# A change to a kernel

A Trainium2 kernel in raw Bass for eight cores. Each change is traced through the code before it is run; then its result is given, and at the end why.

## The inputs

From the reference program:

~~~python
D_MODEL = 1024
BATCH = 1
SEQ = 1024
DEPTH = 1
D_MIX = D_MODEL
D_ATTN = D_MIX // 2
D_CONV = D_MIX - D_ATTN
HEAD_DIM = 64
N_HEADS = D_ATTN // HEAD_DIM
CONV_GROUP = 64
N_CONV_GROUPS = D_CONV // CONV_GROUP
DILATED_CONFIGS = ((128, 1), (512, 4), (2048, 16))
BAND_BLOCK = 128
CONV_WIDTH = 3
FFN_CONV_WIDTH = 3
D_FF = 2816
EPS = 1e-6
kernel_name = "hybrid_dilated_attn_shortconv_convffn"
_drawn_inputs = setup_inputs
def setup_inputs(seed: int = 0) -> dict:
    key = jax.random.key(seed)
    ks = jax.random.split(key, 12)
    f32 = jnp.float32
    n = jax.random.normal
    d_in = 3 * D_ATTN + 3 * D_CONV
    return {
        "x": n(ks[0], (BATCH, SEQ, D_MODEL), f32),
        "norm1_g": 1.0 + 0.02 * n(ks[1], (DEPTH, D_MODEL), f32),
        "w_in": n(ks[2], (DEPTH, D_MODEL, d_in), f32) * D_MODEL ** -0.5,
        "mix_conv_w": n(ks[3], (DEPTH, CONV_WIDTH, D_CONV), f32) * CONV_WIDTH ** -0.5,
        "attn_out_g": 1.0 + 0.02 * n(ks[4], (DEPTH, D_ATTN), f32),
        "conv_out_g": 1.0 + 0.02 * n(ks[5], (DEPTH, D_CONV), f32),
        "w_out": n(ks[6], (DEPTH, D_MIX, D_MODEL), f32) * D_MIX ** -0.5,
        "norm2_g": 1.0 + 0.02 * n(ks[7], (DEPTH, D_MODEL), f32),
        "ffn_up": n(ks[8], (DEPTH, D_MODEL, 2 * D_FF), f32) * D_MODEL ** -0.5,
        "ffn_conv_w": n(ks[9], (DEPTH, FFN_CONV_WIDTH, 2 * D_FF), f32) * FFN_CONV_WIDTH ** -0.5,
        "ffn_down": n(ks[10], (DEPTH, D_FF, D_MODEL), f32) * D_FF ** -0.5,
        "final_norm_g": 1.0 + 0.02 * n(ks[11], (D_MODEL,), f32),
    }
def setup_inputs(seed=0):
    import zlib
    import numpy as np
    out = dict(_drawn_inputs(seed))
    spreads = {}
    factors = {'attn_out_g': 5.34, 'conv_out_g': 5.09, 'norm2_g': 5.042, 'final_norm_g': 2.83}
    for name, (base, spread) in spreads.items():
        noise = np.random.default_rng([zlib.crc32(name.encode()), seed]).standard_normal(out[name].shape)
        drawn = base * np.exp(spread * noise) if base else spread * noise
        out[name] = __import__('jax').numpy.asarray(drawn.astype(out[name].dtype))
    for name, factor in factors.items():
        out[name] = (out[name] * factor).astype(out[name].dtype)
    return out
~~~

## The kernel

This version passes the check below. Parts that the changes do not touch are left out, as marked.

~~~python
from contextlib import ExitStack
import concourse.bass as bass
from concourse import mybir
F32 = mybir.dt.float32
F32R = mybir.dt.float32r
ALU = mybir.AluOpType
ACT = mybir.ActivationFunctionType
P = 128
CORES = 8
EPS = 1e-6
MASKED = -1e30
HALO = 2
OWN = P + HALO
WIDE = OWN + HALO
HD = 64
B_FREE = 6
B_EARLY, B_LATE = 15, 6
B_RING = B_EARLY + B_LATE
X_RING, WV_RING, WK_RING, PROB_RING, A_RING, WD_RING = 3, 3, 2, 3, 4, 4
OUT_EARLY = 5
PLAIN = 2
DOWN_LAG = 4
SPLIT_LAG = 1
HALO_AT = 2
FIRST = 256
WARM_UP = 8
def score_units(NJ):
    units = list(range(2 * NJ))
    return units[:HALO_AT] + ["halo"] + units[HALO_AT:]
def mixer_steps(NJ):
    steps = [("ss",), ("K", 0, 0), ("rT",), ("K", 0, 1), ("p", "q", 0)]
    for j in range(1, NJ):
        if j == NJ - 1:
            steps.append(("p", "q", j))
        steps += [("K", j, 0), ("K", j, 1)]
        if j < NJ - 1:
            steps.append(("p", "q", j))
    units = score_units(NJ)
    fills = [[("p", what, j)] for j in range(NJ) for what in "cub"]
    for j in range(NJ - 1):
        fills[3 * j + 4].append(("cst", j))
    extra = len(fills) - len(units)
    done, values_of = set(), None
    for n, unit in enumerate(units):
        if n < extra:
            steps += fills.pop(0)
        if n >= 2:
            steps += [("tp", units[n - 2], 0), ("tp", units[n - 2], 1)]
            done.add(units[n - 2])
        steps.append(("qk", unit))
        steps += fills.pop(0) + [("soft", unit)]
        if values_of is not None and ("as", values_of) not in steps:
            steps.append(("as", values_of))
        pair = 0 if values_of is None else values_of + 1
        if {"halo", 2 * pair, 2 * pair + 1} <= done:
            steps.append(("pv", pair))
            values_of = pair
    steps += [("tp", units[-2], 0), ("cst", NJ - 1)]
    if ("as", values_of) not in steps:
        steps.append(("as", values_of))
    steps.append(("tp", units[-2], 1))
    early = [("outA", d) for d in range(OUT_EARLY)]
    return (steps + early[:2] + [("tp", units[-1], 0), ("tp", units[-1], 1)] + early[2:3]
            + [("pv", NJ - 1)] + early[3:4] + [("as", NJ - 1)] + early[4:])
def out_steps(KT):
    steps = [("outB", d) for d in range(OUT_EARLY)]
    return steps + [("out", d) for d in range(OUT_EARLY, KT)] + [("up", 0, "g"), ("st2",), ("up", 0, "v")]
def mlp_steps(NI):
    steps = []
    for i in range(1, NI):
        steps += [("up", i, "g"), ("up", i, "v")]
        if i >= DOWN_LAG:
            steps.append(("down", i - DOWN_LAG))
        if i == DOWN_LAG:
            steps.append(("residual",))
    return steps + [("down", i) for i in range(NI - DOWN_LAG, NI)]
def ring_use(s):
    if s[0] in ("outB", "out"):
        return ("out", s[1])
    return s if s[0] in ("K", "p", "cst", "up") else None
def ring_banks(uses):
    first_out = next(n for n, use in enumerate(uses) if use[0] == "out")
    last = {2: -3, 3: -2, 4: -1}
    plan = {}
    for n, use in enumerate(uses):
        if n == first_out:
            last.update({0: n - 0.5, 1: n - 0.25})
        bank = min(last, key=lambda b: last[b])
        before = last[bank]
        plan[use] = (bank, before if before >= 0 and before == int(before) else None)
        last[bank] = n
    return plan
def build_program(nc, xt, xo, wv, wk, wa, wb, wd, params_d, gf, bias_d, half_log_d, halo_bias_d, out):
    KT, _, S = xt.shape
    D = KT * P
    NT = S // P
    HALF = S // 2
    DA = wv.shape[2]
    NJ = DA // P
    NI = wd.shape[0]
    OWN0 = S - OWN
    WIDE0 = S - WIDE
    mix_steps, proj_steps, ffn_steps = mixer_steps(NJ), out_steps(KT), mlp_steps(NI)
    steps = mix_steps + proj_steps + ffn_steps
    uses = [use for use in map(ring_use, steps) if use]
    number = {use: n for n, use in enumerate(uses)}
    banks_of = ring_banks(uses)
# ... lines 108 to 114 left out
    UNITS, HEADS = len(units), 2 * NJ
    HALO_ROWS, HALO_LOW = HEADS * HALO, 32
    ctx = ExitStack()
    with ctx:
        def sb(name, shape, dt=F32, scope=ctx):
            return scope.enter_context(nc.sbuf_tensor(name, shape, dt))
        def sem(name):
            return ctx.enter_context(nc.semaphore(name))
# ... lines 123 to 125 left out
        NPAR = 2 * KT + 5 * NJ + 3 * 2 * NI
# ... lines 127 to 139 left out
        mix = sb("mix", [P, KT, OWN])
        final_ss = sb("final_ss", [P, 4])
        V = sb("V", [P, NT, DA])
        with ExitStack() as mixer:
# ... lines 144 to 187 left out
        a_hi = sb("a_hi", [P, NI, P], F32R)
        a_lo = sb("a_lo", [P, NI, P], F32R)
# ... lines 190 to 194 left out
        result = sb("result", [P, D])
        wd_raw = sb("wd_raw", [P, WD_RING, D])
        wd_hi = sb("wd_hi", [P, WD_RING, D], F32R)
        wd_lo = sb("wd_lo", [P, WD_RING, D], F32R)
        def b_slot(n):
            slot = n % B_RING
            return b_early[:, B_EARLY - 1 - slot] if slot < B_EARLY else b_late[:, slot - B_EARLY]
        score = ctx.enter_context(nc.psum_tensor("score", [P, S], F32))
        rest = [ctx.enter_context(nc.psum_tensor(f"bank{n}", [P, 512], F32)) for n in range(2, 8)]
# ... lines 204 to 206 left out
        down_banks = [banks[6], banks[7]]
# ... lines 208 to 236 left out
        wd_hi_made, wd_made = sem("wd_hi_made"), sem("wd_made")
        silu_done, a_made, a_hi_made, a_lo_made = (sem(n) for n in ("silu_done", "a_made", "a_hi_made", "a_lo_made"))
        down_done, down_full = sem("down_done"), sem("down_full")
        final_squared, final_first, final_scaled, final_rstd, result_ready, second_ready = (
            sem(n) for n in ("final_squared", "final_first", "final_scaled", "final_rstd", "result_ready", "second_ready"))
        act_chain, dve_chain = sem("act_chain"), sem("dve_chain")
        stored = sem("stored")
        def half(t, n):
            return t[:, n * HALF:(n + 1) * HALF]
        def own(h):
            return slice(HD, P) if h % 2 else slice(0, HD)
        def opposite(h):
            return own(h + 1)
        def v_bank_free(eng, bank):
            eng.wait_ge(v_by_dve if bank % 2 else v_by_act, bank // 2 + 1)
        first_row, whole = [slice(0, FIRST), slice(FIRST, S)], [slice(0, S)]
        def pieces(k):
            return k + 2
        sum_hi, sum_lo = (sum_parts[:, k % X_RING, :] for k in (KT - 3, KT - 2))
        def x_load(k, part):
            if k == 0:
                return x_first[first_row.index(part)], 16
            return x_in[k % X_RING], 16 * (k // X_RING + (k % X_RING > 0))
        block = ctx.enter_context(nc.Block())
        @block.sync
        def _(sp):
            def load_x(k):
                if k >= X_RING:
                    sp.wait_ge(x_squared, pieces(k - X_RING))
                    sp.wait_ge(h_made, pieces(k - X_RING))
                for part in (first_row if k == 0 else whole):
                    sp.dma_start(x_raw[:, k % X_RING, part], xt[k][:, part]).then_inc(x_load(k, part)[0], 16)
            def load_wv(k):
                if k >= WV_RING:
                    sp.wait_ge(wv_made, k - WV_RING + 1)
                sp.dma_start(wv_raw[:, k % WV_RING, :], wv[k]).then_inc(wv_in[k % WV_RING], 16)
            def load_wk(j):
                if j >= 1:
                    sp.wait_ge(wk_made, j)
                sp.dma_start(wk_raw[:], wk[j]).then_inc(wk_in, 16)
            def load_a(n):
                _, what, j = a_tiles[n]
                if n >= A_RING:
                    sp.wait_ge(ring_full, number[a_tiles[n - A_RING]] + 1)
                sp.dma_start(a_ring[:, n % A_RING], wa[a_order[what, j]]).then_inc(a_in[n % A_RING], 16)
            def load_b(n):
                if n >= B_RING:
                    sp.wait_ge(ring_full, number[b_tiles[n - B_RING]] + 1)
                sp.dma_start(b_slot(n), wb[n]).then_inc(b_in[n % B_RING], 16)
            def load_wd(i):
                if i >= WD_RING:
                    sp.wait_ge(wd_made, i - WD_RING + 1)
                sp.dma_start(wd_raw[:, i % WD_RING, :], wd[i]).then_inc(wd_in[i % WD_RING], 16)
            load_wv(0)
            sp.dma_start(params[:], params_d).then_inc(params_in, 16)
            load_x(0)
            for k in range(1, KT):
                load_wv(k)
                load_x(k)
            load_wk(0)
            sp.dma_start(x_own[:], xo).then_inc(own_in, 16)
            for n in range(A_RING):
                load_a(n)
            sp.dma_start(bias[:], bias_d).then_inc(bias_in, 16)
            sp.dma_start(half_log[:], half_log_d).then_inc(log_in, 16)
            sp.dma_start(halo_prob[:], halo_bias_d).then_inc(halo_in, 16)
            for n in range(NJ):
                if n + 1 < NJ:
                    load_wk(n + 1)
                for m in range(n * B_FREE // NJ, (n + 1) * B_FREE // NJ):
                    load_b(m)
                load_a(A_RING + n)
            late = len(a_tiles) - A_RING - NJ
            for n in range(late):
                load_a(A_RING + NJ + n)
                if n == 0:
                    sp.wait_ge(k_split, 2 * NJ)
                for m in range(B_FREE + n * (B_EARLY - B_FREE) // late, B_FREE + (n + 1) * (B_EARLY - B_FREE) // late):
                    load_b(m)
            sp.wait_ge(score_full, UNITS)
            for n in range(B_EARLY, B_RING):
                load_b(n)
            sp.wait_ge(ring_full, number[a_tiles[-1]] + 1)
            sp.wait_ge(pv_full, NJ)
            loaded = B_RING
            for i in range(NI):
                load_wd(i)
                for n in range(loaded, min(B_RING + 2 * (i + 1), KT + 2 * NI)):
                    load_b(n)
                    loaded = n + 1
                if i == 4:
                    sp.dma_start(gf_row[:], gf.partition_broadcast(P)).then_inc(gf_in, 16)
            for hf in range(2):
                sp.wait_ge(result_ready if hf == 0 else second_ready, 1)
                sp.dma_start(half(out, hf), half(result, hf)).then_inc(stored, 16)
            sp.wait_ge(stored, 32)
        ALL_CONSTS = 8
        @block.gpsimd
        def _(pool):
            made = 0
            def const(ins):
                nonlocal made
                made += 1
                ins.then_inc(consts, 1)
                pool.wait_ge(consts, made)
            const(pool.memset(mean_all[:], 1.0 / D))
            const(pool.memset(eps[:], EPS))
            const(pool.memset(ident[:], 0.0))
            const(pool.affine_select(out=ident[:], in_=ident[:], compare_op=ALU.not_equal, fill=1.0, base=0,
                                     pattern=[[-1, P]], channel_multiplier=1))
            const(pool.memset(mean_parts[:].bitcast(F32), 1.0 / D))
            const(pool.memset(mean_group[:], 0.0))
            const(pool.memset(mean_group[0:HD, 0:HD], 1.0 / HD))
            const(pool.memset(mean_group[HD:P, HD:P], 1.0 / HD))
            assert made == ALL_CONSTS
        @block.scalar
        def _(act):
            chain = 0
            def rsqrt(dst, src, done, bias):
                nonlocal chain
                chain += 1
                act.activation(dst, src, ACT.Ln, bias=bias).then_inc(act_chain, 1)
                act.wait_ge(act_chain, chain)
                act.activation(dst, dst, ACT.Exp, scale=-0.5).then_inc(done, 1)
            def split_wk(j):
                act.wait_ge(wk_in, 16 * (j + 1))
                if j >= WK_RING:
                    act.wait_ge(ring_full, number["K", j - WK_RING, 1] + 1)
                act.activation(wk_hi[:, j % WK_RING], wk_raw[:], ACT.Copy).then_inc(wk_hi_made, 1)
            def split_wd(i):
                act.wait_ge(wd_in[i % WD_RING], 16 * (i // WD_RING + 1))
                if i >= WD_RING:
                    act.wait_ge(down_done, i - WD_RING + 1)
                act.activation(wd_hi[:, i % WD_RING], wd_raw[:, i % WD_RING], ACT.Copy).then_inc(wd_hi_made, 1)
            act.preload_act_table_set("natural_log_exp_and_others")
            for k in range(KT):
                n = k % WV_RING
                act.wait_ge(wv_in[n], 16 * (k // WV_RING + 1))
                if k >= WV_RING:
                    act.wait_ge(v_step, k - WV_RING + 1)
                act.activation(wv_hi[:, n, :], wv_raw[:, n, :], ACT.Copy).then_inc(wv_hi_made, 1)
                if k == 0:
                    act.wait_ge(params_in, 16)
                for part in (first_row if k == 0 else whole):
                    x = x_raw[:, k % X_RING, part]
                    act.wait_ge(*x_load(k, part))
                    act.activation(h_hi[:, k, part], x, ACT.Copy, scale=g1[:, k:k + 1]).then_inc(h_hi_made, 1)
                if k >= 3:
                    act.wait_ge(ss_summed, k - 2)
# ... lines 386 to 389 left out
            act.wait_ge(h_made, pieces(KT - 2))
            act.activation(sum_hi, x_sq[:, 0, :], ACT.Copy).then_inc(ss_hi_made, 1)
            for s in range(0, NT, 2):
                act.wait_ge(v_full, s + 1)
                act.activation(V[:, s, :], banks[s], ACT.Copy).then_inc(v_by_act, 1)
            def mlp_tile(s):
                _, i, what = s
                if what == "g":
                    act.wait_ge(ring_drained, number["up", i, "g"] + 1)
                    act.activation(act_z[:, i % 2, :], z["g"][:, i % 2, :], ACT.Silu).then_inc(silu_done, 1)
                    if i >= SPLIT_LAG:
                        split_wd(i - SPLIT_LAG)
                else:
                    act.wait_ge(a_made, i + 1)
                    act.activation(a_hi[:, i, :], a_full[:, i % 2, :], ACT.Copy).then_inc(a_hi_made, 1)
            for s in steps:
                use = ring_use(s)
# ... lines 407 to 410 left out
                elif s[0] == "rT":
                    act.wait_ge(rT_full, 1)
                    act.activation(rstd_col[:, :], turn[0][:, 0:NT * 32].rearrange("p (s r) -> p s r", r=32)[:, :, 0],
                                   ACT.Copy).then_inc(rstd_col_ready, 1)
                elif s[0] == "K":
                    _, j, hf = s
                    n = 2 * j + hf
                    act.wait_ge(ring_drained, number[s] + 1)
                    for h in (2 * j, 2 * j + 1):
                        staged = k_stage[own(h), n % 2, :]
                        act.activation(half(k_parts[own(h), h, :], hf), staged, ACT.Copy).then_inc(k_hi_made, 1)
                    if hf == 0 and j < NJ - 1:
                        split_wk(j + 1)
# ... lines 424 to 430 left out
                elif s[0] == "tp":
# ... lines 432 to 435 left out
                    if unit == "halo":
                        act.activation(probT[:, :, tiles, 0:HALO],
                                       t[:, 0:NT // 2 * HALO_ROWS].rearrange("p (c h t) -> p h c t", c=NT // 2, h=HEADS),
                                       ACT.Copy).then_inc(turn_drained, 1)
                    else:
                        act.activation(probT[:, unit, tiles, HALO:OWN], t.rearrange("p (c q) -> p c q", q=P),
                                       ACT.Copy).then_inc(turn_drained, 1)
                elif s[0] == "pv":
                    j = s[1]
                    act.wait_ge(pv_full, j + 1)
                    act.activation(o_sq[:, :], pv_bank[:, 0:OWN], ACT.Square).then_inc(o_squared, 1)
                elif s[0] == "as":
# ... lines 448 to 451 left out
                    rsqrt(o_r[:, :], pv_bank[:, 256:256 + OWN], o_r_ready, eps[:, 0:1])
                elif s[0] == "p" and s[1] == "q":
                    j = s[2]
                    act.wait_ge(ring_drained, number[s] + 1)
                    for h in (2 * j, 2 * j + 1):
                        for rows in (own(h), opposite(h)):
                            act.activation(q_hi[rows, h, :], q_stage[own(h), j % 2, :], ACT.Copy).then_inc(q_hi_made, 1)
                elif s[0] == "p" and s[1] == "u":
                    j = s[2]
                    act.wait_ge(ring_drained, number[s] + 1)
                    act.activation(y[:, j % 2, :], cu[:, 2:WIDE], ACT.Copy, scale=mix_w[:, 2, j:j + 1]).then_inc(y_started, 1)
                elif s[0] == "p" and s[1] == "b":
                    j = s[2]
                    act.wait_ge(ring_drained, number[s] + 1)
                    act.activation(y_sq[:, j % 2, :], y[:, j % 2, :], ACT.Square).then_inc(y_squared, 1)
                elif s[0] == "cst":
                    j = s[1]
                    act.wait_ge(ring_full, number[s] + 1)
                    if j >= 1:
                        act.wait_ge(ring_drained, number["cst", j - 1] + 1)
                    rsqrt(y_r[:, :], banks[banks_of[s][0]][:, 0:OWN], y_r_ready, eps[:, 0:1])
                elif use and use[0] == "out":
                    d = s[1]
                    act.wait_ge(ring_drained, number[use] + 1)
                    act.activation(h2[:, d, :], xm[:, d, :], ACT.Copy, scale=g2[:, d:d + 1]).then_inc(h2_ready, 1)
                    act.activation(xm_sq[:, d, :], xm[:, d, :], ACT.Square).then_inc(xm_squared, 1)
                elif s[0] == "st2":
                    act.wait_ge(st2_full, 1)
                    rsqrt(rstd2[:, :], banks[5][:, 0:OWN], rstd2_ready, eps[:, 0:1])
                elif s[0] == "up" and s != ("up", 0, "g"):
                    if s == ("up", 0, "v"):
                        mlp_tile(("up", 0, "g"))
                    mlp_tile(s)
            for i in range(NI - SPLIT_LAG, NI):
                split_wd(i)
            act.preload_act_table_set("natural_log_exp_and_others")
            for hf in range(2):
                act.wait_ge(down_full, hf + 1)
                squares = (h2, h2_norm)[hf].rearrange("p k t -> p (k t)")[:, 0:HALF]
                act.activation(squares, down_banks[hf], ACT.Square, scale=float(D) ** -0.5,
                               accum_out=final_ss[:, hf:hf + 1]).then_inc(final_squared, 1)
            act.wait_ge(final_squared, 2)
            act.wait_ge(final_first, 1)
            rsqrt(final_ss[:, 3:4], final_ss[:, 1:2], final_rstd, final_ss[:, 2:3])
            act.wait_ge(final_rstd, 1)
            act.wait_ge(final_scaled, 2)
            act.activation(half(result, 1), half(result, 1), ACT.Copy, scale=final_ss[:, 3:4]).then_inc(second_ready, 1)
        @block.vector
        def _(dve):
            chain = 0
            def link(ins):
                nonlocal chain
                chain += 1
                ins.then_inc(dve_chain, 1)
                return chain
            def split_wk(j):
                n = j % WK_RING
                dve.wait_ge(wk_hi_made, j + 1)
                dve.tensor_tensor(wk_lo[:, n], wk_raw[:], wk_hi[:, n].bitcast(F32),
                                  ALU.subtract).then_inc(wk_made, 1)
            def split_wd(i):
                n = i % WD_RING
                dve.wait_ge(wd_hi_made, i + 1)
                dve.tensor_tensor(wd_lo[:, n], wd_raw[:, n], wd_hi[:, n].bitcast(F32), ALU.subtract).then_inc(wd_made, 1)
            for k in range(KT):
                n = k % WV_RING
                dve.wait_ge(wv_hi_made, k + 1)
                dve.tensor_tensor(wv_lo[:, n, :], wv_raw[:, n, :], wv_hi[:, n, :].bitcast(F32),
                                  ALU.subtract).then_inc(wv_made, 1)
                for m, part in enumerate(first_row if k == 0 else whole):
                    dve.wait_ge(h_hi_made, m + 1 if k == 0 else pieces(k))
                    dve.scalar_tensor_tensor(out=h_lo[:, k, part], in0=x_raw[:, k % X_RING, part], scalar=g1[:, k:k + 1],
                                             in1=h_hi[:, k, part].bitcast(F32), op0=ALU.mult, op1=ALU.subtract).then_inc(h_made, 1)
                if k >= 1:
                    dve.wait_ge(x_squared, pieces(k))
                    if k >= 2:
                        dve.wait_ge(ss_summed, k - 1)
                    dve.tensor_tensor(x_sq[:, 0, :], x_sq[:, 0, :], x_sq[:, 1 + k % 2, :], ALU.add).then_inc(ss_summed, 1)
            split_wk(0)
            dve.wait_ge(ss_hi_made, 1)
            dve.tensor_tensor(sum_lo, x_sq[:, 0, :], sum_hi.bitcast(F32), ALU.subtract).then_inc(ss_split, 1)
            for s in range(1, NT, 2):
                dve.wait_ge(v_full, s + 1)
                dve.tensor_copy(V[:, s, :], banks[s]).then_inc(v_by_dve, 1)
            def mlp_tile(s):
# ... lines 537 to 539 left out
                dve.wait_ge(ring_full, number[use] + 1)
                if i == 0 and what == "g":
                    dve.wait_ge(rstd2_ready, 1)
                p = banks[banks_of[use][0]][:, 0:OWN]
                if i < PLAIN:
                    scaled = link(dve.tensor_tensor(ub[what][:, n, :], p, rstd2[:, :], ALU.mult))
                    dve.wait_ge(dve_chain, scaled)
                    p = ub[what][:, n, :]
                tile = i if what == "g" else NI + i
                zw = z[what][:, n, :]
                made = link(dve.tensor_scalar(zw, p[:, 2:OWN], ffn_w[:, 2, tile:tile + 1], None, ALU.mult))
                for tap in (1, 0):
                    dve.wait_ge(dve_chain, made)
                    ins = dve.scalar_tensor_tensor(out=zw, in0=p[:, tap:tap + P], scalar=ffn_w[:, tap, tile:tile + 1],
                                                   in1=zw, op0=ALU.mult, op1=ALU.add)
                    if tap == 1:
                        made = link(ins)
# ... lines 557 to 560 left out
                else:
                    dve.wait_ge(silu_done, i + 1)
                    dve.wait_ge(ring_drained, number[use] + 1)
                    dve.tensor_tensor(a_full[:, n, :], act_z[:, n, :], zw, ALU.mult).then_inc(a_made, 1)
                    if i >= SPLIT_LAG:
                        split_wd(i - SPLIT_LAG)
            def add_squares(d):
                dve.wait_ge(xm_squared, d + 1)
                if d >= 2:
                    dve.wait_ge(squares_summed, d - 1)
                dve.tensor_tensor(xm_sq[:, 0, :], xm_sq[:, 0, :], xm_sq[:, d, :], ALU.add).then_inc(squares_summed, 1)
            def low_part(i):
                dve.wait_ge(a_hi_made, i + 1)
                dve.tensor_tensor(a_lo[:, i, :], a_full[:, i % 2, :], a_hi[:, i, :].bitcast(F32),
                                  ALU.subtract).then_inc(a_lo_made, 1)
            for s in steps:
                use = ring_use(s)
# ... lines 578 to 595 left out
                elif s[0] == "K":
                    _, j, hf = s
                    n = 2 * j + hf
                    if n >= 2:
                        dve.wait_ge(k_hi_made, 2 * (n - 1))
                        dve.wait_ge(k_split, n - 1)
                    dve.tensor_tensor(k_stage[:, n % 2, :], p, half(rstd, hf), ALU.mult).then_inc(ring_drained, 1)
                    dve.wait_ge(ring_drained, number[s] + 1)
                    for m, h in enumerate((2 * j, 2 * j + 1)):
# ... lines 605 to 610 left out
                elif s[0] == "p":
                    _, what, j = s
                    if what == "q":
                        if j == 0:
                            dve.wait_ge(dve_chain, zeroed)
                        if j >= 2:
                            dve.wait_ge(q_hi_made, 4 * (j - 1))
                            dve.wait_ge(q_split, 2 * (j - 1))
                        dve.tensor_scalar(q_stage[:, j % 2, :], p[:, HALO:WIDE], HD ** -0.5, None, ALU.mult).then_inc(ring_drained, 1)
                        dve.wait_ge(ring_drained, number[s] + 1)
                        for m, h in enumerate((2 * j, 2 * j + 1)):
# ... lines 622 to 632 left out
                    elif what == "u":
                        dve.wait_ge(ring_drained, number["p", "c", j] + 1)
                        dve.tensor_tensor(cu[:, :], p[:, 0:WIDE], c_sb[:, :], ALU.mult).then_inc(ring_drained, 1)
                    else:
                        yj = y[:, j % 2, :]
                        dve.wait_ge(y_started, j + 1)
                        for tap in (1, 0):
                            n = link(dve.scalar_tensor_tensor(out=yj, in0=cu[:, tap:tap + OWN], scalar=mix_w[:, tap, j:j + 1],
                                                              in1=yj, op0=ALU.mult, op1=ALU.add))
                            dve.wait_ge(dve_chain, n)
                        dve.tensor_tensor(yj, p[:, HALO:WIDE], yj, ALU.mult).then_inc(ring_drained, 1)
                elif s[0] == "cst":
                    j = s[1]
                    dve.wait_ge(y_r_ready, j + 1)
                    dve.scalar_tensor_tensor(out=mix[:, NJ + j, :], in0=y[:, j % 2, :], scalar=conv_g[:, j:j + 1],
                                             in1=y_r[:, :], op0=ALU.mult, op1=ALU.mult).then_inc(ring_drained, 1)
                elif s[0] == "qk":
                    unit = s[1]
# ... lines 651 to 670 left out
                    dve.wait_ge(dve_chain, done)
                    dve.tensor_scalar(m_neg[on, n:n + 1], m_raw[on, n:n + 1], -1.0, None, ALU.mult).then_inc(logits_ready, 1)
                    if unit != "halo" and unit < HEADS - 1:
                        if unit == 0:
                            dve.wait_ge(log_in, 16)
                        dve.scalar_tensor_tensor(out=bias[:, :], in0=bias[:, :], scalar=0.5, in1=half_log[:, :], op0=ALU.mult,
                                                 op1=ALU.add).then_inc(bias_stepped, 1)
                elif s[0] == "soft":
                    unit = s[1]
                    n = place[unit]
                    rows = halo_prob[:, :] if unit == "halo" else prob[:, unit % PROB_RING, :]
                    dve.wait_ge(exps_ready, n + 1)
                    on = slice(0, HALO_ROWS) if unit == "halo" else slice(0, P)
                    done = link(dve.reciprocal(m_raw[on, n:n + 1], p_sum[on, n:n + 1]))
                    dve.wait_ge(dve_chain, done)
                    dve.tensor_scalar(rows, rows, m_raw[on, n:n + 1], None, ALU.mult).then_inc(probs_ready, 1)
                elif s[0] == "as":
                    j = s[1]
                    dve.wait_ge(o_r_ready, j + 1)
                    dve.scalar_tensor_tensor(out=mix[:, j, :], in0=pv_bank[:, 0:OWN], scalar=attn_g[:, j:j + 1],
                                             in1=o_r[:, :], op0=ALU.mult, op1=ALU.mult).then_inc(pv_drained, 1)
                elif use and use[0] == "out":
                    d = s[1]
                    dve.tensor_tensor(xm[:, d, :], p[:, 0:OWN], x_own[:, d, HALO:WIDE], ALU.add).then_inc(ring_drained, 1)
                    if d >= 2:
                        add_squares(d - 1)
                    if d == KT - 1:
                        add_squares(d)
                elif s[0] == "up" and s != ("up", 0, "g"):
                    if s == ("up", 0, "v"):
                        mlp_tile(("up", 0, "g"))
                    mlp_tile(s)
                    if s == ("up", 0, "v"):
                        for d in range(KT):
                            dve.tensor_tensor(h2_norm[:, d, :], h2[:, d, :], rstd2[:, :], ALU.mult).then_inc(h2_scaled, 1)
            low_part(NI - 1)
            for i in range(NI - SPLIT_LAG, NI):
                split_wd(i)
            dve.wait_ge(gf_in, 16)
            for hf in range(2):
                dve.wait_ge(final_squared, hf + 1)
                dve.tensor_tensor(half(result, hf), down_banks[hf], half(gf_row, hf), ALU.mult).then_inc(final_scaled, 1)
                if hf == 0:
                    dve.tensor_tensor(final_ss[:, 2:3], final_ss[:, 0:1], eps[:, 0:1], ALU.add).then_inc(final_first, 1)
            dve.wait_ge(final_scaled, 2)
            dve.wait_ge(final_rstd, 1)
            dve.tensor_scalar(half(result, 0), half(result, 0), final_ss[:, 3:4], None, ALU.mult).then_inc(result_ready, 1)
        @block.tensor
        def _(pe):
            def product(p, lhs, rhs, first, last):
                (l_hi, l_lo), (r_hi, r_lo) = lhs, rhs
                pe.matmul(p, l_hi, r_hi, start=first, stop=False)
                pe.matmul(p, l_hi, r_lo, start=False, stop=False)
                return pe.matmul(p, l_lo, r_hi, start=False, stop=last)
            pe.wait_ge(consts, 1)
            for _ in range(WARM_UP):
                pe.matmul(banks[7][:, 0:P], mean_all[:, :], mean_all[:, :], start=True, stop=True)
            early = range(FIRST // P)
            for (made, h_part), (w_made, w_part) in (((h_hi_made, h_hi), (wv_hi_made, wv_hi)), ((h_hi_made, h_hi), (wv_made, wv_lo)),
                                                     ((h_made, h_lo), (wv_made, wv_hi))):
                pe.wait_ge(made, 1)
                pe.wait_ge(w_made, 1)
                for t in early:
                    pe.matmul(banks[t], h_part[:, 0, t * P:(t + 1) * P], w_part[:, 0, :], start=h_part is h_hi and w_part is wv_hi,
                              stop=False)
            for k in range(KT):
                n = k % WV_RING
                pe.wait_ge(wv_made, k + 1)
                pe.wait_ge(h_made, pieces(k))
                for t in range(len(early) if k == 0 else 0, NT):
                    slots = slice(t * P, (t + 1) * P)
                    ins = product(banks[t], (h_hi[:, k, slots], h_lo[:, k, slots]), (wv_hi[:, n, :], wv_lo[:, n, :]),
                                  k == 0, k == KT - 1)
                    if k == KT - 1:
                        ins.then_inc(v_full, 1)
                if k < KT - 1:
                    ins.then_inc(v_step, 1)
            pe.wait_ge(consts, ALL_CONSTS)
            def free_ring(use):
                bank, before = banks_of[use]
                if before is not None:
                    pe.wait_ge(ring_drained, before + 1)
                elif bank < 2:
                    pe.wait_ge(logits_ready, UNITS)
                else:
                    v_bank_free(pe, bank)
                return banks[bank]
            def ring_tile(use, tile, rhs, ks, p, first, last):
                for k in ks:
                    if use == ("out", 0) and k >= NJ:
                        pe.wait_ge(ring_drained, number["cst", k - NJ] + 1)
                    elif use == ("out", 0):
                        pe.wait_ge(pv_drained, k + 1)
                    elif use == ("up", 0, "g"):
                        pe.wait_ge(h2_ready, k + 1)
                    elif use == ("up", PLAIN, "g"):
                        pe.wait_ge(h2_scaled, k + 1)
                    ins = pe.matmul(p, tile[:, k, :], rhs(k), start=first and k == ks[0], stop=last and k == ks[-1])
                return ins
            def a_tile(n):
                pe.wait_ge(a_in[n % A_RING], 16 * (n // A_RING + 1))
                return a_ring[:, n % A_RING]
            def b_tile(n):
                pe.wait_ge(b_in[n % B_RING], 16 * (n // B_RING + 1))
                return b_slot(n)
            def out_tile(d, ks, first, last):
                use = ("out", d)
                p = free_ring(use) if first else banks[banks_of[use][0]]
                return ring_tile(use, b_tile(d), lambda k: mix[:, k, :], ks, p[:, 0:OWN], first, last)
            EARLY = list(range(NJ, KT - 1)) + list(range(NJ - 2)) + [KT - 1, NJ - 2]
            for s in steps:
# ... lines 782 to 814 left out
                elif s[0] == "qk":
# ... lines 816 to 822 left out
                    for hf in range(2):
                        if unit == "halo":
                            for h in range(HEADS):
                                ins = pe.matmul(half(score[0:HALO_LOW + HALO_ROWS, :], hf), q_halo[:, h, :],
                                                half(k_parts[:, h, :], hf), start=h == 0, stop=h == HEADS - 1)
                        else:
                            pe.matmul(half(score, hf), q_hi[:, unit, HALO:OWN], half(k_parts[:, unit, :], hf), start=True, stop=False)
                            ins = pe.matmul(half(score, hf), q_lo[:, unit, HALO:OWN], half(k_parts[:, unit, :], hf),
                                            start=False, stop=True)
                    ins.then_inc(score_full, 1)
                elif s[0] == "tp":
# ... lines 834 to 860 left out
                elif s[0] == "as":
                    j = s[1]
                    pe.wait_ge(o_squared, j + 1)
                    pe.matmul(pv_bank[:, 256:256 + OWN], mean_group[:, :], o_sq[:, :], start=True, stop=True).then_inc(o_stat, 1)
                elif s[0] == "outA":
                    out_tile(s[1], EARLY, True, False)
                elif s[0] == "outB":
                    pe.wait_ge(pv_drained, NJ)
                    out_tile(s[1], [NJ - 1], False, True).then_inc(ring_full, 1)
                elif s[0] == "out":
                    out_tile(s[1], EARLY + [NJ - 1], True, True).then_inc(ring_full, 1)
                elif s[0] == "st2":
                    pe.wait_ge(squares_summed, KT - 1)
                    pe.wait_ge(turn_drained, len(tps))
                    pe.matmul(banks[5][:, 0:OWN], mean_all[:, :], xm_sq[:, 0, :], start=True, stop=True).then_inc(st2_full, 1)
                elif s[0] == "up":
                    _, i, what = s
                    p = free_ring(s)
                    ring_tile(s, b_tile(KT + 2 * i + "gv".index(what)), lambda k: (h2 if i < PLAIN else h2_norm)[:, k, :], range(KT),
                              p[:, 0:OWN], True, True).then_inc(ring_full, 1)
                elif s[0] == "down":
                    i = s[1]
                    n = i % WD_RING
                    pe.wait_ge(a_lo_made, i + 1)
                    pe.wait_ge(wd_made, i + 1)
                    if i == 0:
                        pe.wait_ge(turn_drained, len(tps))
                        pe.wait_ge(pv_drained, NJ)
                    for hf in range(2):
                        ins = product(down_banks[hf], (a_hi[:, i, :], a_lo[:, i, :]), (half(wd_hi[:, n, :], hf), half(wd_lo[:, n, :], hf)),
                                      i == 0, i == NI - 1)
                        if i == NI - 1:
                            ins.then_inc(down_full, 1)
                    if i < NI - 1:
                        ins.then_inc(down_done, 1)
                elif s[0] == "residual":
                    for d in range(KT):
                        at = d % 4 * P
                        pe.matmul(down_banks[d // 4][:, at:at + P], xm[:, d, HALO:OWN], ident[:, :], start=False, stop=False)
def position_tables(S, core, heads):
    import numpy as np
    key = P * (core + 1) - S + np.arange(S)[None, :]
    def tables(query):
        dist = query - key
        seen = sum(((dist >= 0) & (dist <= window) & (dist % dilation == 0)).astype(np.int64)
                   for window, dilation in ((128, 1), (512, 4), (2048, 16)))
        seen = np.where((key < 0) & (query >= 0), 0, seen)
        return dist, np.where(seen > 0, np.log(np.maximum(seen, 1)), MASKED)
    dist, logs = tables(P * core + np.arange(P)[:, None])
    first = np.where(logs > MASKED, -0.5 * dist + logs, MASKED)
    halo_dist, halo_logs = tables(P * core - HALO + np.arange(HALO)[:, None])
    halo = np.zeros((heads, HALO, S))
    for h in range(heads):
        halo[h] = np.where(halo_logs > MASKED, -2.0 ** -(h + 1) * halo_dist + halo_logs, MASKED)
    return first.astype(np.float32), (0.5 * logs).astype(np.float32), halo.reshape(heads * HALO, S).astype(np.float32)
def kernel(x, norm1_g, w_in, mix_conv_w, attn_out_g, conv_out_g, w_out, norm2_g, ffn_up, ffn_conv_w, ffn_down,
           final_norm_g):
    import numpy as np
    import concourse.bacc as bacc
    from concourse.bass_utils import run_bass_kernel_spmd
    S, D = x.shape[1:]
    DA = attn_out_g.shape[1]
    F = ffn_down.shape[1]
    KT, NJ, NI = D // P, DA // P, F // P
    def by_column(w):
        return np.ascontiguousarray(w.reshape(KT, P, -1, P).transpose(2, 1, 0, 3))
    def channels(v):
        return v.reshape(-1, P).T
    w_in, w_out, up = np.asarray(w_in)[0], np.asarray(w_out)[0], by_column(np.asarray(ffn_up)[0])
    q, k, v, b, c, u = (w_in[:, n * DA:(n + 1) * DA] for n in range(6))
    pairs = np.stack([up[:NI], up[NI:]], 1).reshape(2 * NI, P, KT, P)
    shared = {
        "wv": np.ascontiguousarray(v.reshape(KT, P, DA)),
        "wk": by_column(k),
        "wa": np.concatenate([by_column(w) for w in (q, c, u, b)]),
        "wb": np.concatenate([by_column(w_out), pairs]),
        "wd": np.ascontiguousarray(np.asarray(ffn_down)[0].reshape(NI, P, D)),
        "params": np.ascontiguousarray(np.concatenate(
            [channels(np.asarray(a)) for a in (norm1_g, norm2_g, attn_out_g, conv_out_g, mix_conv_w, ffn_conv_w)], 1)),
# ... lines 940 to 943 left out
    for core in range(CORES):
# ... lines 945 to 947 left out
        maps.append({"xt": turned, "xo": np.ascontiguousarray(turned[:, :, S - WIDE:].transpose(1, 0, 2)), **shared,
                     "bias": first, "half_log": half_log, "halo_bias": halo})
    nc = bacc.Bacc("TRN2", target_bir_lowering=False, num_devices=CORES, dynamic_dma_scratch_size=1024)
    names = ("xt", "xo", "wv", "wk", "wa", "wb", "wd", "params", "gf", "bias", "half_log", "halo_bias")
    args = [nc.dram_tensor(f"in_{n}", maps[0][n].shape, mybir.dt.from_np(maps[0][n].dtype), kind="ExternalInput").ap()
            for n in names]
    out = nc.dram_tensor("out", (P, D), F32, kind="ExternalOutput").ap()
    build_program(nc, *args, out)
    maps = [{f"in_{n}": m[n] for n in names} for m in maps]
    r = run_bass_kernel_spmd(nc, maps, core_ids=list(range(CORES)))
    return np.concatenate([r.results[core]["out"] for core in range(CORES)])[None]
~~~

## The check

Each version is built for the chip and then run in the instruction-level simulator with its race detector on. The run must end, and the outputs must be finite and agree with the reference within bounds. A version can fail by a data race, a semaphore race, a deadlock, NaN or inf, wrong values, a read of memory that it has not written, or a refusal by the build. The simulator fills memory that was never written with NaN and refuses most reads of bytes that still belong to an earlier tile.

## Change 1, to the kernel above

~~~diff
--- before.py
+++ after.py
@@ -20,6 +20,8 @@
 OUT_EARLY = 5
 PLAIN = 2
 DOWN_LAG = 4
+SIDED = 3
+DVE_OUT = 640
 SPLIT_LAG = 1
 HALO_AT = 2
 FIRST = 256
@@ -73,7 +75,8 @@
             steps.append(("down", i - DOWN_LAG))
         if i == DOWN_LAG:
             steps.append(("residual",))
-    return steps + [("down", i) for i in range(NI - DOWN_LAG, NI)]
+    steps += [("down", i) for i in range(NI - DOWN_LAG, NI - SIDED)]
+    return steps + [("side", i, hf) for hf in range(2) for i in range(NI - SIDED, NI)]
 def ring_use(s):
     if s[0] in ("outB", "out"):
         return ("out", s[1])
@@ -326,9 +329,8 @@
                     loaded = n + 1
                 if i == 4:
                     sp.dma_start(gf_row[:], gf.partition_broadcast(P)).then_inc(gf_in, 16)
-            for hf in range(2):
-                sp.wait_ge(result_ready if hf == 0 else second_ready, 1)
-                sp.dma_start(half(out, hf), half(result, hf)).then_inc(stored, 16)
+            sp.wait_ge(result_ready, 1)
+            sp.dma_start(out[:, 0:DVE_OUT], result[:, 0:DVE_OUT]).then_inc(stored, 16)
             sp.wait_ge(stored, 32)
         ALL_CONSTS = 8
         @block.gpsimd
@@ -495,7 +497,9 @@
             rsqrt(final_ss[:, 3:4], final_ss[:, 1:2], final_rstd, final_ss[:, 2:3])
             act.wait_ge(final_rstd, 1)
             act.wait_ge(final_scaled, 2)
-            act.activation(half(result, 1), half(result, 1), ACT.Copy, scale=final_ss[:, 3:4]).then_inc(second_ready, 1)
+            act.activation(result[:, DVE_OUT:D], result[:, DVE_OUT:D], ACT.Copy, scale=final_ss[:, 3:4]).then_inc(second_ready, 1)
+            act.wait_ge(second_ready, 1)
+            act.dma_start(out[:, DVE_OUT:D], result[:, DVE_OUT:D]).then_inc(stored, 16)
         @block.vector
         def _(dve):
             chain = 0
@@ -704,17 +708,23 @@
                         for d in range(KT):
                             dve.tensor_tensor(h2_norm[:, d, :], h2[:, d, :], rstd2[:, :], ALU.mult).then_inc(h2_scaled, 1)
             low_part(NI - 1)
-            for i in range(NI - SPLIT_LAG, NI):
+            for i in range(NI - SPLIT_LAG, NI - 1):
                 split_wd(i)
+            last = (NI - 1) % WD_RING
+            dve.wait_ge(wd_hi_made, NI)
+            for hf in range(2):
+                dve.tensor_tensor(half(wd_lo[:, last], hf), half(wd_raw[:, last], hf), half(wd_hi[:, last], hf).bitcast(F32),
+                                  ALU.subtract).then_inc(wd_made, 1)
             dve.wait_ge(gf_in, 16)
             for hf in range(2):
-                dve.wait_ge(final_squared, hf + 1)
+                dve.wait_ge(down_full, hf + 1)
                 dve.tensor_tensor(half(result, hf), down_banks[hf], half(gf_row, hf), ALU.mult).then_inc(final_scaled, 1)
                 if hf == 0:
+                    dve.wait_ge(final_squared, 1)
                     dve.tensor_tensor(final_ss[:, 2:3], final_ss[:, 0:1], eps[:, 0:1], ALU.add).then_inc(final_first, 1)
             dve.wait_ge(final_scaled, 2)
             dve.wait_ge(final_rstd, 1)
-            dve.tensor_scalar(half(result, 0), half(result, 0), final_ss[:, 3:4], None, ALU.mult).then_inc(result_ready, 1)
+            dve.tensor_scalar(result[:, 0:DVE_OUT], result[:, 0:DVE_OUT], final_ss[:, 3:4], None, ALU.mult).then_inc(result_ready, 1)
         @block.tensor
         def _(pe):
             def product(p, lhs, rhs, first, last):
@@ -888,11 +898,17 @@
                         pe.wait_ge(pv_drained, NJ)
                     for hf in range(2):
                         ins = product(down_banks[hf], (a_hi[:, i, :], a_lo[:, i, :]), (half(wd_hi[:, n, :], hf), half(wd_lo[:, n, :], hf)),
-                                      i == 0, i == NI - 1)
-                        if i == NI - 1:
-                            ins.then_inc(down_full, 1)
-                    if i < NI - 1:
-                        ins.then_inc(down_done, 1)
+                                      i == 0, False)
+                    ins.then_inc(down_done, 1)
+                elif s[0] == "side":
+                    _, i, hf = s
+                    n = i % WD_RING
+                    pe.wait_ge(a_lo_made, i + 1)
+                    pe.wait_ge(wd_made, i + 1 + (i == NI - 1 and hf))
+                    ins = product(down_banks[hf], (a_hi[:, i, :], a_lo[:, i, :]), (half(wd_hi[:, n, :], hf), half(wd_lo[:, n, :], hf)),
+                                  False, i == NI - 1)
+                    if i == NI - 1:
+                        ins.then_inc(down_full, 1)
                 elif s[0] == "residual":
                     for d in range(KT):
                         at = d % 4 * P
~~~

### Trace

1. The hunks, in order.
   - Constants `SIDED = 3` and `DVE_OUT = 640` are added.
   - `mlp_steps` keeps `("down", i)` up to NI-SIDED and ends with `("side", i, hf)`, outer loop hf.
   - SP now stores only `out[:, 0:640]` after `result_ready`, then waits `stored` for 32.
   - ACT scales `result[:, 640:1024]`, waits `second_ready` and issues its own store.
   - DVE splits the last `wd_lo` slot in two halves, each raising `wd_made`. Its product with `gf_row` waits on `down_full` instead of `final_squared`, and its last scaling covers columns 0 to 639.
   - PE raises `down_done` on every "down" step, gains the "side" branch, and raises `down_full` there.

2. Step list. NI = 2816/128 = 22. In the main loop i runs from 1 to 21 and "down" covers 0 to 17. The tail adds "down" 18, since range(18, 19) has one element. Then come side 19, 20, 21 with hf=0 and side 19, 20, 21 with hf=1. Each tile reaches each bank once. `ring_use(("side", ...))` returns None, so the ring plan is unchanged. The printed ACT and DVE branches do not match "side", and `use and ...` guards None. Parts of the dispatch chains are left out.

3. Accumulation flags. "down" 0 starts both banks with `start=True`, later products use False, and "residual" also uses `start=False`. Side 21 passes `last=True` in each bank. Does hf-major order mix groups? No: `down_banks` are banks 6 and 7, one group each. The Trainium skill's PSUM page puts a zero region within one bank, and no new start is issued. The sums are the same terms.

4. `down_done`. It is raised after down 0 to 18, so it reaches 19. ACT's `split_wd(i)` waits for `i - WD_RING + 1`. The first such wait is i=4 for 1, a middle one is i=12 for 9, and the last is i=21 for 18. All are met before any side step is needed, so the missing increments at 19 and 20 starve nobody.

5. `wd_made`. In `mlp_tile`, DVE splits tiles 0 to 20, giving 21. With SPLIT_LAG = 1, `range(NI - SPLIT_LAG, NI - 1)` is range(21, 21), which is empty. The last slot is 21 % 4 = 1. The wait `wd_hi_made` ≥ 22 is met by ACT's tail `split_wd(21)`, and the halves raise the count to 22 and 23. Side 19 waits 20, side 20 waits 21, side 21 hf=0 waits 22, and side 21 hf=1 waits 22+1 = 23. SP's `load_wd(21)` waits 18. Every count is reachable.

6. Reuse of the wd slots. Could the halves overwrite `wd_lo` slot 1 while down 17 reads it? ACT waited `down_done` ≥ 18 before writing `wd_hi` for tile 21, and DVE waits on that write. Down 17 has therefore completed. Slots 3 and 0, used by sides 19 and 20, have no later writer.

7. Legality of the halves. `half(t, n)` slices a two-dimensional view `wd_lo[:, last]` of shape [128, 1024] into 512 columns. The inputs are SBUF tensors starting at partition 0, and `.bitcast(F32)` is the same form as in `split_wd`. Nothing is refused here.

8. `result`. DVE writes columns 0-511 and 512-1023, raising `final_scaled` to 2. DVE waits 2 and `final_rstd`, then scales 0-639. ACT waits both as well and scales 640-1023. The two ranges are disjoint, and columns 512-639 are written and rescaled on DVE behind its own wait.

9. Stores. SP's store follows `result_ready` ≥ 1. ACT's follows `second_ready` ≥ 1, which is a wait on completion of ACT's own write, so the DMA cannot run ahead of it. `stored` takes 16 from each queue. The only wait is for the full 32, so no partial mixture can satisfy it early.

10. Cycle at the tail? DVE's half 0 needs `down_full` 1, then `final_squared` 1, which ACT raises after its first Square. ACT's rsqrt needs `final_first`, raised by DVE after `final_squared` 1. ACT issues both Squares before that wait. No cycle forms. `final_ss[:, 0:1]` is read only after the moved `final_squared` wait, so it is written.

11. The removed wait. Formerly `dve.wait_ge(final_squared, hf + 1)` stood before DVE read `down_banks[hf]`. ACT's read is `act.activation(squares, down_banks[hf], ACT.Square, ...)`, after `act.wait_ge(down_full, hf + 1)`. DVE's read is now `dve.tensor_tensor(half(result, hf), down_banks[hf], ...)` after the same `down_full` value. Does anything else order the two reads of bank 6?
   - DVE's preceding `gf_in` wait concerns a load.
   - The moved `final_squared` wait stands after the bank-6 product.
   - ACT does not wait for `final_scaled` before either Square.

   So when side 21, hf=0 completes, both engines may start on all 128 partitions of bank 6.

12. Is read against read harmless? The values would be equal under ordinary memory rules. The Trainium skill's PSUM page says otherwise: two engines on one bank and quadrant at the same time raise a collision, ScalarE read against VectorE read included, and colliding reads return wrong data. Both reads cover 512 columns, so they overlap for hundreds of nanoseconds.

13. Bank 7. DVE reaches its second product after `final_squared` 1, `final_first` being raised on the way. ACT enters its second Square after its first and `down_full` 2. The final_squared 1 wait orders only ACT's bank-6 Square, so bank 7 is exposed in the same way.

14. PE against the bank-6 readers. After `down_full` 1, PE writes only bank 7 in sides 19, 20 and 21 of hf=1. The banks differ, so that overlap is sound.

15. ACT's scratch writes to `h2` and `h2_norm` still follow `down_full`. PE's matmuls complete in order, so the "up" reads are finished by then. The split sides add no fault there.

16. Weighing. The counts, slots, flags and stores hold together. The one broken ordering is between ACT's Square and DVE's gain product on the same bank, first bank 6 and then bank 7. Both are released by the same increment with no edge between them. The forecast is a PSUM bank conflict reported as a race. The doubt is whether the checker treats two reads as a conflict; if it does not, the values agree and the version would pass.

Verdict before the run: it fails with a data race (chance of passing: 36 in 100).

### Result

The version failed with a data race.

~~~text
PsumBankConflict: PSUM bank conflict (core 0): Activation READ(bank6) and the earlier DVE READ(bank6) both use PSUM bank 6, partitions 0-31, and nothing orders them: the earlier instruction is DVE instruction #427 and engine Activation is only synchronized with DVE instructions through #425.
Prior Instruction I-1588 : DVE TensorTensor wait:S[down_full]>=1 out=[dt.float32@result_set:[[1024, 128], [1, 512]]] in=[dt.float32@bank6_set:[[512, 128], [1, 512]], dt.float32@gf_row_set:[[1024, 128], [1, 512]]] op=AluOpType.mult  update:S[final_scaled]++1
Current Instruction I-699 : ACT Activation wait:S[down_full]>=1 out=[dt.float32@h2_set:[[1040, 128], [1, 512]], dt.float32@final_ss_set:[[4, 128], [1, 1]]] in=[dt.float32@bank6_set:[[512, 128], [1, 512]], 0, 0.03125, 0] func=ActivationFunctionType.Square  update:S[final_squared]++1
~~~

## Trying a fix

Step 11 found this fault. DVE #427 is the `gf_row` product reading bank6, and the Activation is the Square; both wait only for `down_full` ≥ 1, while ACT is synchronized with DVE through #425. Step 13's bank 7 pair needs the same repair.

~~~diff
--- before.py
+++ after.py
@@ -718,5 +718,5 @@
             dve.wait_ge(gf_in, 16)
             for hf in range(2):
-                dve.wait_ge(down_full, hf + 1)
+                dve.wait_ge(final_squared, hf + 1)
                 dve.tensor_tensor(half(result, hf), down_banks[hf], half(gf_row, hf), ALU.mult).then_inc(final_scaled, 1)
                 if hf == 0:
~~~

Each DVE product now starts after ACT's Square of the same bank has completed, and that Square follows `down_full`, so PE's writes are ordered too. Both Squares precede ACT's wait for `final_first`, so no cycle forms. The inner wait for 1 becomes redundant. The counts of `wd_made` and `stored` are untouched; a fault in the split sides or in ACT's store could still have been hidden, but none shows in the printed lines. Chance of passing: 93 in 100.

The patched version passed the check.

The run confirms that the order cures the reported fault; the patched version was not run on a chip. Bank 7, which the message does not show, is ordered by the same line. For both banks, the patch gives up starting the product before the Square of the same bank has completed; the split sides and stores stay.

## Why change 1 failed

The deciding rule, in the Trainium skill's PSUM page, is that accesses by two engines to one bank and quadrant must be ordered, reads included. Before the change, `dve.wait_ge(final_squared, hf + 1)` held each product until ACT's Square of that bank had completed. A chip would meet the fault if the reads overlap: for overlapping streams of ScalarE and VectorE reads that page reports the collision error on 20 of 20 executes, and says that colliding readers mostly get wrong data.

The trace in hindsight. The forecast was right. Step 12 goes too far in saying that the two reads overlap: the code and the message show that nothing orders them, so they may. Steps 11 and 12 decided it. The result settles step 16's doubt: the checker does object to reads against reads. Step 13's bank-7 exposure holds by the code, though the failing run does not report it; the patched version lacks it, since its second product waits for `final_squared` 2. Step 2 noted that parts of the dispatch chains are left out.

To carry over. When a wait on another engine's completed PSUM read is replaced by a wait on the producer, check that the two readers of that bank are still ordered, because on trn2 even two reads on one bank and quadrant collide if they overlap in time.
